# A change to a kernel

A Trainium2 kernel in Tile. Each change is traced through the code before it is run; then its result is given, and at the end why.

## The inputs

From the reference program:

~~~python
D_MODEL = 2048
BATCH = 1
SEQ = 1024
DEPTH = 1
D_MIX = D_MODEL
D_ATTN = D_MIX // 2
D_POOL = D_MIX - D_ATTN
HEAD_DIM = 128
N_HEADS = D_ATTN // HEAD_DIM
ROPE_DIM = HEAD_DIM // 4
ROPE_THETA = 500000.0
DILATED_PATTERNS = ((128, 1), (512, 4), (2048, 16))
POOL_WINDOWS = (2, 4, 8, 16)
N_POOL_GROUPS = len(POOL_WINDOWS)
POOL_GROUP_DIM = D_POOL // N_POOL_GROUPS
D_IN = 3 * D_ATTN + D_POOL + D_MIX
LN_EPS = 1e-5
DEEPNORM_ALPHA = (2.0 * DEPTH) ** 0.25
DEEPNORM_BETA = (8.0 * DEPTH) ** -0.25
kernel_name = "hybrid_dilated_attn_pool_deepnorm"
_drawn_inputs = setup_inputs
def setup_inputs(seed: int = 0) -> dict:
    key = jax.random.key(seed)
    ks = jax.random.split(key, 8)
    x = jax.random.normal(ks[0], (BATCH, SEQ, D_MODEL), jnp.float32)
    w_in = jax.random.normal(ks[1], (DEPTH, D_MODEL, D_IN), jnp.float32) * D_MODEL ** -0.5
    w_pool = jax.random.normal(ks[2], (DEPTH, N_POOL_GROUPS, POOL_GROUP_DIM, POOL_GROUP_DIM), jnp.float32) * POOL_GROUP_DIM ** -0.5
    pool_scale = 1.0 + 0.02 * jax.random.normal(ks[3], (DEPTH, D_POOL), jnp.float32)
    w_out = jax.random.normal(ks[4], (DEPTH, D_MIX, D_MODEL), jnp.float32) * (D_MIX ** -0.5) * DEEPNORM_BETA
    ln_gain = 1.0 + 0.02 * jax.random.normal(ks[5], (DEPTH, D_MODEL), jnp.float32)
    ln_bias = 0.02 * jax.random.normal(ks[6], (DEPTH, D_MODEL), jnp.float32)
    return {"x": x, "w_in": w_in, "w_pool": w_pool, "pool_scale": pool_scale,
            "w_out": w_out, "ln_gain": ln_gain, "ln_bias": ln_bias}
def setup_inputs(seed=0):
    import zlib
    import numpy as np
    out = dict(_drawn_inputs(seed))
    spreads = {}
    factors = {}
    for name, (base, spread) in spreads.items():
        noise = np.random.default_rng([zlib.crc32(name.encode()), seed]).standard_normal(out[name].shape)
        drawn = base * np.exp(spread * noise) if base else spread * noise
        out[name] = __import__('jax').numpy.asarray(drawn.astype(out[name].dtype))
    for name, factor in factors.items():
        out[name] = (out[name] * factor).astype(out[name].dtype)
    return out
~~~

## The kernel

This version passes the check below.

~~~python
import math
from collections import deque
from contextlib import ExitStack
import concourse.bass as bass
import concourse.tile as tile
from concourse import mybir
from concourse._compat import with_exitstack
F32 = mybir.dt.float32
F32R = mybir.dt.float32r
AF = mybir.ActivationFunctionType
ALU = mybir.AluOpType
PSUM = bass.MemoryType.PSUM
DRAM = bass.MemoryType.DRAM
P = 128
S = 1024
D = 2048
KC = D // P
NH = 8
NG = 4
WINDOWS = (2, 4, 8, 16)
PAD = 16
SCALE = 128.0 ** -0.5
ALPHA = 2.0 ** 0.25
EPS = 1e-5
Q0, K0, V0, U0, G0 = 0, 8, 16, 24, 32
class Background:
    def __init__(self, rate):
        self.steps = deque()
        self.rate = rate
        self.credit = 0.0
    def add(self, fn, tag=None):
        self.steps.append((fn, tag))
    def tick(self):
        if not self.steps:
            self.credit = 0.0
            return
        self.credit += self.rate
        while self.credit >= 1.0 and self.steps:
            self.credit -= 1.0
            self.steps.popleft()[0]()
    def drain(self, tag=None):
        if tag is not None and all(t != tag for _, t in self.steps):
            return
        while self.steps:
            fn, t = self.steps.popleft()
            fn()
            if tag is not None and t == tag:
                return
@with_exitstack
def kernel_body(
    ctx: ExitStack,
    tc: tile.TileContext,
    x_t: bass.AP,
    x_n: bass.AP,
    w_in: bass.AP,
    w_pool: bass.AP,
    pool_scale: bass.AP,
    w_out: bass.AP,
    ln_gain: bass.AP,
    ln_bias: bass.AP,
    ident_in: bass.AP,
    mask_in: bass.AP,
    rope_in: bass.AP,
    cor_in: bass.AP,
    out: bass.AP,
):
    nc = tc.nc
    PE, DVE, ACT, POOL, SP = nc.tensor, nc.vector, nc.scalar, nc.gpsimd, nc.sync
    big = ctx.enter_context(tc.tile_pool(name="big", bufs=1))
    wp = ctx.enter_context(tc.tile_pool(name="wp", bufs=3))
    dram = ctx.enter_context(tc.tile_pool(name="dram", bufs=1, space=DRAM))
    ctx.enter_context(tc.manual_schedule())
    y_d = [dram.tile([P, S], F32, name=f"y_d{c}") for c in range(KC)]
    gp_d = [dram.tile([P, S], F32, name=f"gp_d{c}") for c in range(4)]
    def split(hi, lo, src):
        ACT.activation(hi, src, AF.Copy)
        DVE.tensor_tensor(out=lo, in0=src, in1=hi, op=ALU.subtract)
    class Pieces:
        def __init__(self, sources, ahead):
            self.sources = sources
            self.ahead = ahead
            self.raw = deque()
            self.ready = deque()
            self.loaded = 0
            self.made = 0
        def load(self):
            if self.loaded < len(self.sources):
                t = wp.tile([P, 512], F32, name="w_raw")
                SP.dma_start(t, self.sources[self.loaded])
                self.raw.append(t)
                self.loaded += 1
        def split(self):
            if self.made < len(self.sources):
                t = self.raw.popleft()
                hi = wp.tile([P, 512], F32R, name="w_hi")
                lo = wp.tile([P, 512], F32R, name="w_lo")
                split(hi, lo, t)
                self.ready.append((hi, lo))
                self.made += 1
                self.load()
        def start(self):
            for _ in range(self.ahead + 1):
                self.load()
        def take(self):
            while self.made < len(self.sources) and len(self.ready) < self.ahead:
                self.split()
            return self.ready.popleft()
    front = ExitStack()
    at = front.enter_context(tc.tile_pool(name="at", bufs=1))
    ps = front.enter_context(tc.tile_pool(name="ps", bufs=1, space=PSUM))
    rounds = [[V0, Q0], [K0]]
    kinds = {}
    for h in range(NH):
        kinds[Q0 + h] = ("q", h)
        kinds[K0 + h] = ("k", h)
        kinds[V0 + h] = ("v", h)
        kinds[G0 + h] = ("g", h)
        kinds[U0 + h] = ("u", h)
        kinds[G0 + NH + h] = ("p", h)
    rounds = [[G0, Q0], [V0], [K0]]
    for h in range(1, NH):
        rounds += [[G0 + h], [Q0 + h], [V0 + h], [K0 + h]]
    rounds += [[G0 + NH + c] for c in range(4)]
    rounds += [[U0 + c] for c in range(4)]
    for g in (2, 3):
        rounds += [[U0 + 2 * g], [U0 + 2 * g + 1], [G0 + NH + 2 * g], [G0 + NH + 2 * g + 1]]
    order = []
    for r in rounds:
        for pc in range(4):
            for blk in r:
                order.append((blk, pc))
    pieces = Pieces([w_in[blk, pc] for blk, pc in order], 2)
    xh, xl = [None] * KC, [None] * KC
    x_raw = deque()
    def x_load(kc):
        t = at.tile([P, S], F32, name="p_t", bufs=3)
        SP.dma_start(t, x_t[kc])
        x_raw.append(t)
    def x_split(kc):
        t = x_raw.popleft()
        xh[kc] = big.tile([P, S], F32R, name=f"h{kc}")
        xl[kc] = big.tile([P, S], F32R, name=f"l{kc}")
        split(xh[kc], xl[kc], t)
    ident = at.tile([P, P], F32, name="ident")
    mask = at.tile([P, S], F32, name="mask")
    rope = at.tile([32, 2, S], F32, name="rope")
    cor = at.tile([P, NG, PAD], F32, name="cor")
    pscale = at.tile([P, 8], F32, name="pscale")
    def small(name):
        return at.tile([P, 1], F32, name=name, bufs=4)
    bg = Background(0.62)
    heads = {}
    gates = {}
    def qk_evac(ps_t, which, h):
        hi = at.tile([P, S], F32R, name=f"{which}_hi")
        lo = at.tile([P, S], F32R, name=f"{which}_lo")
        heads[which, h] = (hi, lo)
        swap = [(i + 16) % 32 for i in range(32)]
        for f in range(2):
            c = slice(f * 512, f * 512 + 512)
            r = at.tile([32, 512], F32, name="rot")
            DVE.stream_shuffle(r, ps_t[0:32, c], swap)
            DVE.tensor_tensor(out=ps_t[0:32, c], in0=ps_t[0:32, c], in1=rope[:, 0, c], op=ALU.mult)
            DVE.tensor_tensor(out=r, in0=r, in1=rope[:, 1, c], op=ALU.mult)
            DVE.tensor_tensor(out=ps_t[0:32, c], in0=ps_t[0:32, c], in1=r, op=ALU.add)
            split(hi[:, c], lo[:, c], ps_t[:, c])
    def v_evac(ps_t, h):
        vt = at.tile([P, S], F32, name="p_t", bufs=3)
        ACT.activation(vt, ps_t, AF.Copy)
        hi = at.tile([P, 8, P], F32R, name="v_hi")
        lo = at.tile([P, 8, P], F32R, name="v_lo")
        heads["v", h] = (hi, lo)
        def turn(f):
            t = ps.tile([P, 4, P], F32, name="t_ps")
            for j in range(4):
                PE.transpose(t[:, j, :], vt[:, (4 * f + j) * P:(4 * f + j + 1) * P], ident)
            split(hi[:, 4 * f:4 * f + 4, :], lo[:, 4 * f:4 * f + 4, :], t)
        bg.add(lambda: turn(0))
        bg.add(lambda: turn(1), ("v", h))
    def attention(h):
        st = {}
        def scores(b):
            qh, ql = heads["q", h]
            kh, kl = heads["k", h]
            n = (b + 1) * P
            off = S - n
            cuts = [(0, n)] if n <= 512 else [(0, 512), (512, n)] if n != 640 else [(0, 384), (384, 640)]
            pt = at.tile([P, S], F32, name="p_t", bufs=3)
            mx = []
            qs = slice(b * P, b * P + P)
            for i, (c0, c1) in enumerate(cuts):
                s = ps.tile([P, 512], F32, name="s_ps", bufs=2)
                w = c1 - c0
                for j, (a, k) in enumerate(((qh, kh), (qh, kl), (ql, kh))):
                    PE.matmul(s[:, :w], a[:, qs], k[:, c0:c1], start=j == 0, stop=j == 2)
                m = small(f"mx{i}")
                DVE.tensor_tensor_reduce(out=pt[:, c0:c1], in0=s[:, :w], in1=mask[:, off + c0:off + c1],
                                         op0=ALU.add, op1=ALU.max, scale=1.0, scalar=-3.0e38, accum_out=m)
                mx.append(m)
            nm = small("nm")
            if len(mx) == 2:
                DVE.tensor_scalar(nm, mx[0], mx[1], -SCALE, op0=ALU.max, op1=ALU.mult)
            else:
                DVE.tensor_scalar(nm, mx[0], -SCALE, None, op0=ALU.mult)
            den = small("den")
            ACT.activation(pt[:, :n], pt[:, :n], AF.Exp, scale=SCALE, bias=nm, accum_out=den)
            rd = small("rd")
            DVE.reciprocal(rd, den)
            DVE.tensor_scalar(pt[:, :n], pt[:, :n], rd, None, op0=ALU.mult)
            st["p", b] = pt
        def turn(m, j):
            t = ps.tile([P, 2, 2, P], F32, name="t_ps")
            last = j == m
            for i in range(2):
                kc = 2 * j + i
                for e in range(2):
                    b = 2 * m + e
                    if kc > b:
                        continue
                    PE.transpose(t[:, i, e, :], st["p", b][:, kc * P:kc * P + P], ident)
            hi = at.tile([P, 2, 2, P], F32R, name="pt_hi", bufs=2)
            lo = at.tile([P, 2, 2, P], F32R, name="pt_lo", bufs=2)
            st["t", m, j] = (hi, lo)
            if last:
                split(hi[:, 0], lo[:, 0], t[:, 0])
                split(hi[:, 1, 1], lo[:, 1, 1], t[:, 1, 1])
            else:
                split(hi, lo, t)
        def values(m, j):
            vh, vl = heads["v", h]
            hi, lo = st.pop(("t", m, j))
            if j == 0:
                st["o", m] = ps.tile([P, 2, P], F32, name="o_ps")
            o = st["o", m]
            for i in range(2):
                kc = 2 * j + i
                e0 = 1 if j == m and i == 1 else 0
                for n, (a, b) in enumerate(((vh, hi), (vl, hi), (vh, lo))):
                    PE.matmul(o[:, e0:2], a[:, kc, :], b[:, i, e0:2, :],
                              start=kc == 0 and n == 0, stop=kc == 2 * m + 1 and n == 2)
            if j == m:
                y = at.tile([P, 256], F32, name="y_st", bufs=2)
                c = slice(m * 256, m * 256 + 256)
                DVE.tensor_tensor(out=y, in0=st.pop(("o", m)).rearrange("p a b -> p (a b)"),
                                  in1=gates[h][:, c], op=ALU.mult)
                SP.dma_start(y_d[h][:, c], y)
        bg.add(lambda: scores(0))
        bg.add(lambda: scores(1))
        for m in range(4):
            if m < 3:
                bg.add(lambda m=m: scores(2 * m + 2))
            else:
                bg.add(lambda: None)
            for j in range(m + 1):
                def step(m=m, j=j):
                    turn(m, j)
                    if j > 0:
                        values(m, j - 1)
                bg.add(step)
            if m < 3:
                bg.add(lambda m=m: scores(2 * m + 3), ("s", h) if m == 2 else None)
            bg.add(lambda m=m: values(m, m), ("a", h) if m == 3 else None)
    pool_st = {}
    def u_evac(ps_t, c):
        g = c // 2
        w = WINDOWS[g]
        u = at.tile([P, PAD + S], F32, name="p_t", bufs=3)
        POOL.memset(u[:, :PAD], 0.0)
        ACT.activation(u[:, PAD:], ps_t, AF.Copy)
        a = [at.tile([P, PAD + S], F32, name="p_t", bufs=3) for _ in range(2 if w > 2 else 1)]
        hi = at.tile([P, S], F32R, name="q_hi" if c % 2 == 0 else "k_hi")
        lo = at.tile([P, S], F32R, name="q_lo" if c % 2 == 0 else "k_lo")
        pool_st["c", c] = (hi, lo)
        src, k, sh = u, 0, 1
        end = PAD + S
        while sh < w:
            def shift(src=src, dst=a[k % 2], sh=sh):
                lo_c = 2 * sh - 1
                DVE.tensor_tensor(out=dst[:, lo_c:end], in0=src[:, lo_c:end],
                                  in1=src[:, lo_c - sh:end - sh], op=ALU.add)
            bg.add(shift)
            src = a[k % 2]
            k += 1
            sh *= 2
        def mean(tw=src):
            DVE.tensor_tensor(out=tw[:, PAD:2 * PAD], in0=tw[:, PAD:2 * PAD], in1=cor[:, g, :], op=ALU.mult)
            DVE.scalar_tensor_tensor(out=tw[:, PAD:], in0=tw[:, PAD:], scalar=1.0 / w, in1=u[:, PAD:],
                                     op0=ALU.mult, op1=ALU.subtract)
        def parts(tw=src):
            split(hi, lo, tw[:, PAD:])
        bg.add(mean)
        bg.add(parts, ("u", c))
        if c % 2 == 1:
            pool_project(g)
    def pool_project(g):
        def weights():
            t = wp.tile([P, 512], F32, name="y_raw")
            SP.dma_start(t, w_pool[g])
            hi = at.tile([P, 512], F32R, name="pt_hi", bufs=2)
            lo = at.tile([P, 512], F32R, name="pt_lo", bufs=2)
            split(hi, lo, t)
            pool_st["w", g] = (hi, lo)
        bg.steps.appendleft((weights, None))
        for d in range(2):
            if g < 2:
                def fetch(c=2 * g + d):
                    pool_st["g", c] = at.tile([P, S], F32, name="p_t", bufs=3)
                    SP.dma_start(pool_st["g", c], gp_d[c])
                bg.add(fetch)
            for f in range(2):
                def proj(d=d, f=f):
                    if f == 0:
                        pool_st["o", 2 * g + d] = at.tile([P, S], F32, name="gate", bufs=2)
                    po = pool_st["o", 2 * g + d]
                    wh, wl = pool_st["w", g]
                    t = ps.tile([P, 512], F32, name="s_ps", bufs=2)
                    cs = slice(f * 512, f * 512 + 512)
                    for c in range(2):
                        uh, ul = pool_st["c", 2 * g + c]
                        ws = slice(c * 256 + d * P, c * 256 + d * P + P)
                        for n, (a, b) in enumerate(((wh, uh), (wh, ul), (wl, uh))):
                            PE.matmul(t, a[:, ws], b[:, cs], start=c == 0 and n == 0, stop=c == 1 and n == 2)
                    DVE.tensor_scalar(po[:, cs], t, pscale[:, 2 * g + d:2 * g + d + 1], None, op0=ALU.mult)
                bg.add(proj, ("po", 2 * g + d) if f == 1 else None)
            if g < 2:
                bg.add(lambda d=d: pool_gate(2 * g + d, None))
    def pool_gate(c, ps_t):
        if ps_t is None:
            t = pool_st.pop(("g", c))
        else:
            t = at.tile([P, S], F32, name="p_t", bufs=3)
            ACT.activation(t, ps_t, AF.Silu)
        DVE.tensor_tensor(out=t, in0=t, in1=pool_st.pop(("o", c)), op=ALU.mult)
        SP.dma_start(y_d[NH + c], t)
    def evac(blk, ps_t):
        kind, i = kinds[blk]
        if kind in "qk":
            if i > 0:
                bg.drain(("s", i - 1))
            qk_evac(ps_t, kind, i)
            if kind == "k":
                attention(i)
        elif kind == "v":
            if i > 0:
                bg.drain(("a", i - 1))
            v_evac(ps_t, i)
        elif kind == "g":
            gates[i] = at.tile([P, S], F32, name="gate", bufs=2)
            ACT.activation(gates[i], ps_t, AF.Silu)
        elif kind == "p":
            if i < 4:
                t = at.tile([P, S], F32, name="gate", bufs=2)
                ACT.activation(t, ps_t, AF.Silu)
                SP.dma_start(gp_d[i], t)
            else:
                bg.drain(("po", i))
                pool_gate(i, ps_t)
        else:
            bg.drain()
            u_evac(ps_t, i)
    for kc in range(3):
        x_load(kc)
        if kc == 0:
            pieces.start()
    SP.dma_start(ident, ident_in)
    SP.dma_start(rope, rope_in)
    SP.dma_start(mask, mask_in)
    SP.dma_start(cor, cor_in)
    SP.dma_start(pscale, pool_scale)
    for r, blocks in enumerate(rounds):
        tiles = [ps.tile([P, S], F32, name="mm_ps", bufs=2) for _ in blocks]
        for kc in range(KC):
            if r == 0:
                x_split(kc)
                if kc + 3 < KC:
                    x_load(kc + 3)
            if kc % 4 == 0:
                w = [pieces.take() for _ in blocks]
            for t, (wh, wl) in zip(tiles, w):
                es = slice((kc % 4) * P, (kc % 4) * P + P)
                for n, (a, b) in enumerate(((wh, xh), (wh, xl), (wl, xh))):
                    for f in range(2):
                        c = slice(f * 512, f * 512 + 512)
                        PE.matmul(t[:, c], a[:, es], b[kc][:, c], start=kc == 0 and n == 0,
                                  stop=kc == KC - 1 and n == 2)
                bg.tick()
        for blk, t in zip(blocks, tiles):
            evac(blk, t)
    bg.drain()
    front.close()
    zp = ctx.enter_context(tc.tile_pool(name="zp", bufs=1))
    ps2 = ctx.enter_context(tc.tile_pool(name="ps2", bufs=8, space=PSUM))
    gain = zp.tile([P, D], F32, name="gain")
    bias = zp.tile([P, D], F32, name="bias")
    half = zp.tile([P, 1], F32, name="half")
    POOL.memset(half, -0.5)
    pieces = Pieces([w_out[d, k] for sg in range(2) for d in range(4 - sg) for k in range(KC)], 2)
    yt, last = {}, {}
    y_raw = deque()
    def slot(k, sg, shape):
        i = k // 2 + 8 * sg
        return (big.tile(shape, F32R, name=f"h{i}"), big.tile(shape, F32R, name=f"l{i}"))
    def side_load(src):
        t = wp.tile([P, 512], F32, name="y_raw")
        SP.dma_start(t, src)
        y_raw.append(t)
    def y_load(k, sg):
        side_load(y_d[k][:, sg * 512:sg * 512 + 512])
    def side_split(tiles, k, sg):
        if k % 2 == 0:
            tiles[k // 2, sg] = slot(k, sg, [P, 2, 512])
        hi, lo = tiles[k // 2, sg]
        split(hi[:, k % 2], lo[:, k % 2], y_raw.popleft())
    zs = {}
    def z_load(st):
        z = zp.tile([P, D], F32, name="z", bufs=4)
        SP.dma_start(z, x_n[st])
        stats = zp.tile([P, 4, 6], F32, name="stats", bufs=4)
        zs[st] = (z, stats)
    def residual(st, d, t):
        z, stats = zs[st]
        c = slice(d * 512, d * 512 + 512)
        DVE.scalar_tensor_tensor(out=z[:, c], in0=z[:, c], scalar=ALPHA, in1=t, op0=ALU.mult, op1=ALU.add)
        DVE.bn_stats(out=stats[:, d, :], in_=z[:, c])
    def norm(st):
        z, stats = zs[st]
        mv = zp.tile([P, 2], F32, name="mv", bufs=2)
        DVE.bn_aggr(out=mv, in_=stats)
        rs = zp.tile([P, 1], F32, name="rs", bufs=2)
        DVE.tensor_scalar(rs, mv[:, 1:2], EPS, None, op0=ALU.add)
        POOL.tensor_tensor(out=rs, in0=rs, in1=half, op=ALU.pow)
        for f in range(4):
            c = slice(f * 512, f * 512 + 512)
            DVE.scalar_tensor_tensor(out=z[:, c], in0=z[:, c], scalar=mv[:, 0:1], in1=gain[:, c],
                                     op0=ALU.subtract, op1=ALU.mult)
            DVE.scalar_tensor_tensor(out=z[:, c], in0=z[:, c], scalar=rs, in1=bias[:, c],
                                     op0=ALU.mult, op1=ALU.add)
            if f % 2 == 1:
                c = slice(f * 512 - 512, f * 512 + 512)
                SP.dma_start(out[st * P:st * P + P, c], z[:, c])
    def mm3(o, k, st, wh, wl):
        hi, lo = yt[k // 2, st // 4]
        ss = slice((st % 4) * P, (st % 4) * P + P)
        for n, (a, b) in enumerate(((hi, wh), (hi, wl), (lo, wh))):
            PE.matmul(o, a[:, k % 2, ss], b, start=k == 0 and n == 0, stop=k == KC - 1 and n == 2)
    pieces.start()
    for k in range(3):
        y_load(k, 0)
    for sg in range(2):
        for d in range(4 - sg):
            tiles = [ps2.tile([P, 512], F32, name="o2") for _ in range(4)]
            for k in range(KC):
                if sg == 0 and d == 0:
                    side_split(yt, k, 0)
                    if k + 3 < KC:
                        y_load(k + 3, 0)
                    if k == 3:
                        SP.dma_start(gain, bass.AP(tensor=ln_gain.tensor, offset=ln_gain.offset, ap=[[0, P], [1, D]]))
                        SP.dma_start(bias, bass.AP(tensor=ln_bias.tensor, offset=ln_bias.offset, ap=[[0, P], [1, D]]))
                    if k >= 4 and k % 2 == 0 and k < 12:
                        z_load(k // 2 - 2)
                if sg == 0 and d == 2:
                    y_load(k, 1)
                    if k >= 2:
                        side_split(yt, k - 2, 1)
                if sg == 0 and d == 3 and k < 2:
                    side_split(yt, KC - 2 + k, 1)
                if sg == 1 and d >= 1 and k % 2 == 0:
                    n = k // 2 + 8 * (d - 1)
                    side_load(w_out[3, n])
                    if n >= 1:
                        side_split(last, n - 1, 0)
                wh, wl = pieces.take()
                for i in range(4):
                    mm3(tiles[i], k, 4 * sg + i, wh, wl)
            for i in range(4):
                residual(4 * sg + i, d, tiles[i])
        if sg == 0:
            for i in range(4):
                norm(i)
                z_load(4 + i)
    side_split(last, KC - 1, 0)
    for st in range(4, 8):
        t = ps2.tile([P, 512], F32, name="o2")
        for k in range(KC):
            wh, wl = last[k // 2, 0]
            mm3(t, k, st, wh[:, k % 2], wl[:, k % 2])
        residual(st, 3, t)
        norm(st)
def _constants(np):
    half = 16
    inv = (np.float32(500000.0) ** (-(np.float32(2.0) * np.arange(half, dtype=np.float32)) / np.float32(32))).astype(np.float32)
    ang = (np.arange(S, dtype=np.float32)[:, None] * inv[None, :]).astype(np.float32).astype(np.float64)
    cos = np.cos(ang).T.astype(np.float32)
    sin = np.sin(ang).T.astype(np.float32)
    rope = np.stack([np.concatenate([cos, cos]), np.concatenate([-sin, sin])], axis=1)
    dist = np.arange(P)[:, None] - np.arange(S)[None, :] + (S - P)
    count = (((dist >= 0) & (dist <= 128)).astype(np.int64) + ((dist >= 0) & (dist <= 512) & (dist % 4 == 0))
             + ((dist >= 0) & (dist % 16 == 0)))
    mask = np.where(count > 0, np.log(np.maximum(count, 1)) / SCALE, -1e30).astype(np.float32)
    cor = np.ones((P, NG, PAD), np.float32)
    for g, w in enumerate(WINDOWS):
        cor[:, g, :w] = (w / (np.arange(w) + 1.0)).astype(np.float32)
    return np.eye(P, dtype=np.float32), mask, np.ascontiguousarray(rope), cor
def kernel(**inputs):
    import numpy as np
    import concourse.bacc as _bacc
    from concourse.bass_utils import run_bass_kernel_spmd as _run
    x = np.asarray(inputs["x"])[0]
    w_in = np.asarray(inputs["w_in"])[0]
    w_pool = np.asarray(inputs["w_pool"])[0]
    w_out = np.asarray(inputs["w_out"])[0]
    ident, mask, rope, cor = _constants(np)
    host = {
        "x_t": x.T.reshape(KC, P, S),
        "x_n": x.reshape(S // P, P, D),
        "w_in": w_in.reshape(4, 4, P, 48, P).transpose(3, 0, 2, 1, 4).reshape(48, 4, P, 512),
        "w_pool": w_pool.reshape(NG, 2, P, 256).transpose(0, 2, 1, 3).reshape(NG, P, 512),
        "pool_scale": np.asarray(inputs["pool_scale"])[0].reshape(8, P).T,
        "w_out": w_out.reshape(KC, P, 4, 512).transpose(2, 0, 1, 3),
        "ln_gain": np.asarray(inputs["ln_gain"]),
        "ln_bias": np.asarray(inputs["ln_bias"]),
        "ident": ident, "mask": mask, "rope": rope, "cor": cor,
    }
    nc = _bacc.Bacc("TRN2", target_bir_lowering=False, num_devices=1, dynamic_dma_scratch_size=1024)
    arrays, args = {}, []
    for name, a in host.items():
        a = np.ascontiguousarray(a)
        arrays[f"in_{name}_dram"] = a
        args.append(nc.dram_tensor(f"in_{name}_dram", a.shape, mybir.dt.from_np(a.dtype), kind="ExternalInput").ap())
    args.append(nc.dram_tensor("out_0_dram", (S, D), F32, kind="ExternalOutput").ap())
    with tile.TileContext(nc) as tc:
        kernel_body(tc, *args)
    r = _run(nc, [arrays], core_ids=[0])
    return r.results[0]["out_0_dram"].reshape(1, S, D)
~~~

## The check

Each version is built for the chip and then run in the instruction-level simulator with its race detector on. The run must end, and the outputs must be finite and agree with the reference within bounds. A version can fail by a data race, a semaphore race, a deadlock, NaN or inf, wrong values, a read of memory that it has not written, or a refusal by the build. The simulator fills memory that was never written with NaN and refuses most reads of bytes that still belong to an earlier tile. Tile gives a tile its slot at its first write; tiles of one tag take their slots in the order in which the code first writes them, while other ready work may be reordered; a deadlock over slots is found when the kernel is built.

## Change 1, to the kernel above

~~~diff
--- before.py
+++ after.py
@@ -28,9 +28,20 @@
         self.steps = deque()
         self.rate = rate
         self.credit = 0.0
+        self.held = []
+    def later(self, fn, ticks):
+        self.held.append([ticks, fn])
+    def flush(self):
+        for _, fn in self.held:
+            fn()
+        self.held = []
     def add(self, fn, tag=None):
         self.steps.append((fn, tag))
     def tick(self):
+        for h in self.held:
+            h[0] -= 1
+        while self.held and self.held[0][0] <= 0:
+            self.held.pop(0)[1]()
         if not self.steps:
             self.credit = 0.0
             return
@@ -67,7 +78,7 @@
     nc = tc.nc
     PE, DVE, ACT, POOL, SP = nc.tensor, nc.vector, nc.scalar, nc.gpsimd, nc.sync
     big = ctx.enter_context(tc.tile_pool(name="big", bufs=1))
-    wp = ctx.enter_context(tc.tile_pool(name="wp", bufs=3))
+    wp = ctx.enter_context(tc.tile_pool(name="wp", bufs=1))
     dram = ctx.enter_context(tc.tile_pool(name="dram", bufs=1, space=DRAM))
     ctx.enter_context(tc.manual_schedule())
     y_d = [dram.tile([P, S], F32, name=f"y_d{c}") for c in range(KC)]
@@ -76,39 +87,44 @@
         ACT.activation(hi, src, AF.Copy)
         DVE.tensor_tensor(out=lo, in0=src, in1=hi, op=ALU.subtract)
     class Pieces:
-        def __init__(self, sources, ahead):
+        def __init__(self, sources, n_raw, n_split):
             self.sources = sources
-            self.ahead = ahead
+            self.n_raw = n_raw
+            self.n_split = n_split
             self.raw = deque()
             self.ready = deque()
             self.loaded = 0
             self.made = 0
+            self.done = 0
         def load(self):
             if self.loaded < len(self.sources):
-                t = wp.tile([P, 512], F32, name="w_raw")
+                t = wp.tile([P, 512], F32, name="w_raw", bufs=self.n_raw)
                 SP.dma_start(t, self.sources[self.loaded])
                 self.raw.append(t)
                 self.loaded += 1
         def split(self):
             if self.made < len(self.sources):
                 t = self.raw.popleft()
-                hi = wp.tile([P, 512], F32R, name="w_hi")
-                lo = wp.tile([P, 512], F32R, name="w_lo")
+                hi = wp.tile([P, 512], F32R, name="w_hi", bufs=self.n_split)
+                lo = wp.tile([P, 512], F32R, name="w_lo", bufs=self.n_split)
                 split(hi, lo, t)
                 self.ready.append((hi, lo))
                 self.made += 1
                 self.load()
         def start(self):
-            for _ in range(self.ahead + 1):
+            for _ in range(self.n_raw):
                 self.load()
+        def fill(self):
+            while self.made < len(self.sources) and self.made - self.done < self.n_split:
+                self.split()
         def take(self):
-            while self.made < len(self.sources) and len(self.ready) < self.ahead:
-                self.split()
+            self.fill()
             return self.ready.popleft()
-    front = ExitStack()
-    at = front.enter_context(tc.tile_pool(name="at", bufs=1))
-    ps = front.enter_context(tc.tile_pool(name="ps", bufs=1, space=PSUM))
-    rounds = [[V0, Q0], [K0]]
+        def retire(self):
+            self.done += 1
+    ps = ctx.enter_context(tc.tile_pool(name="ps", bufs=1, space=PSUM))
+    at_stack = ExitStack()
+    at = at_stack.enter_context(tc.tile_pool(name="at", bufs=1))
     kinds = {}
     for h in range(NH):
         kinds[Q0 + h] = ("q", h)
@@ -117,7 +133,7 @@
         kinds[G0 + h] = ("g", h)
         kinds[U0 + h] = ("u", h)
         kinds[G0 + NH + h] = ("p", h)
-    rounds = [[G0, Q0], [V0], [K0]]
+    rounds = [[V0, G0, Q0], [K0]]
     for h in range(1, NH):
         rounds += [[G0 + h], [Q0 + h], [V0 + h], [K0 + h]]
     rounds += [[G0 + NH + c] for c in range(4)]
@@ -129,18 +145,22 @@
         for pc in range(4):
             for blk in r:
                 order.append((blk, pc))
-    pieces = Pieces([w_in[blk, pc] for blk, pc in order], 2)
+    sources = [w_in[blk, pc] for blk, pc in order]
+    sources += [w_out[d, k] for sg in range(2) for d in range(4 - sg) for k in range(KC)]
+    pieces = Pieces(sources, 3, 4)
     xh, xl = [None] * KC, [None] * KC
     x_raw = deque()
     def x_load(kc):
         t = at.tile([P, S], F32, name="p_t", bufs=3)
-        SP.dma_start(t, x_t[kc])
+        for c in ((slice(0, 512), slice(512, 1024)) if kc == 0 else (slice(0, S),)):
+            SP.dma_start(t[:, c], x_t[kc][:, c])
         x_raw.append(t)
     def x_split(kc):
         t = x_raw.popleft()
         xh[kc] = big.tile([P, S], F32R, name=f"h{kc}")
         xl[kc] = big.tile([P, S], F32R, name=f"l{kc}")
-        split(xh[kc], xl[kc], t)
+        for c in ((slice(0, 512), slice(512, 1024)) if kc == 0 else (slice(0, S),)):
+            split(xh[kc][:, c], xl[kc][:, c], t[:, c])
     ident = at.tile([P, P], F32, name="ident")
     mask = at.tile([P, S], F32, name="mask")
     rope = at.tile([32, 2, S], F32, name="rope")
@@ -151,22 +171,31 @@
     bg = Background(0.62)
     heads = {}
     gates = {}
-    def qk_evac(ps_t, which, h):
+    def qk_evac(halves, which, h):
         hi = at.tile([P, S], F32R, name=f"{which}_hi")
         lo = at.tile([P, S], F32R, name=f"{which}_lo")
         heads[which, h] = (hi, lo)
         swap = [(i + 16) % 32 for i in range(32)]
+        cols = [slice(0, 512), slice(512, 1024)]
+        rot = at.tile([32, S], F32, name="rot")
+        def swapped():
+            for t, c in zip(halves, cols):
+                DVE.stream_shuffle(rot[:, c], t[0:32], swap)
+        def cosine():
+            for t, c in zip(halves, cols):
+                DVE.tensor_tensor(out=t[0:32], in0=t[0:32], in1=rope[:, 0, c], op=ALU.mult)
+                POOL.tensor_tensor(out=rot[:, c], in0=rot[:, c], in1=rope[:, 1, c], op=ALU.mult)
+        def total(f):
+            t = halves[f][0:32]
+            DVE.tensor_tensor(out=t, in0=t, in1=rot[:, cols[f]], op=ALU.add)
+            ACT.activation(hi[:, cols[f]], halves[f], AF.Copy)
+        def rest(f):
+            DVE.tensor_tensor(out=lo[:, cols[f]], in0=halves[f], in1=hi[:, cols[f]], op=ALU.subtract)
+        return [swapped, cosine, lambda: total(0), lambda: (total(1), rest(0)), lambda: rest(1)]
+    def v_evac(halves, h):
+        vt = at.tile([P, S], F32, name="p_t", bufs=3)
         for f in range(2):
-            c = slice(f * 512, f * 512 + 512)
-            r = at.tile([32, 512], F32, name="rot")
-            DVE.stream_shuffle(r, ps_t[0:32, c], swap)
-            DVE.tensor_tensor(out=ps_t[0:32, c], in0=ps_t[0:32, c], in1=rope[:, 0, c], op=ALU.mult)
-            DVE.tensor_tensor(out=r, in0=r, in1=rope[:, 1, c], op=ALU.mult)
-            DVE.tensor_tensor(out=ps_t[0:32, c], in0=ps_t[0:32, c], in1=r, op=ALU.add)
-            split(hi[:, c], lo[:, c], ps_t[:, c])
-    def v_evac(ps_t, h):
-        vt = at.tile([P, S], F32, name="p_t", bufs=3)
-        ACT.activation(vt, ps_t, AF.Copy)
+            ACT.activation(vt[:, f * 512:f * 512 + 512], halves[f], AF.Copy)
         hi = at.tile([P, 8, P], F32R, name="v_hi")
         lo = at.tile([P, 8, P], F32R, name="v_lo")
         heads["v", h] = (hi, lo)
@@ -239,11 +268,13 @@
                     PE.matmul(o[:, e0:2], a[:, kc, :], b[:, i, e0:2, :],
                               start=kc == 0 and n == 0, stop=kc == 2 * m + 1 and n == 2)
             if j == m:
-                y = at.tile([P, 256], F32, name="y_st", bufs=2)
+                if m % 2 == 0:
+                    st["y"] = at.tile([P, 512], F32, name="y_st")
+                y = st["y"][:, (m % 2) * 256:(m % 2) * 256 + 256]
                 c = slice(m * 256, m * 256 + 256)
                 DVE.tensor_tensor(out=y, in0=st.pop(("o", m)).rearrange("p a b -> p (a b)"),
                                   in1=gates[h][:, c], op=ALU.mult)
-                SP.dma_start(y_d[h][:, c], y)
+                bg.later(lambda y=y, c=c: SP.dma_start(y_d[h][:, c], y), 2)
         bg.add(lambda: scores(0))
         bg.add(lambda: scores(1))
         for m in range(4):
@@ -261,16 +292,19 @@
                 bg.add(lambda m=m: scores(2 * m + 3), ("s", h) if m == 2 else None)
             bg.add(lambda m=m: values(m, m), ("a", h) if m == 3 else None)
     pool_st = {}
-    def u_evac(ps_t, c):
+    def u_evac(halves, c):
         g = c // 2
         w = WINDOWS[g]
         u = at.tile([P, PAD + S], F32, name="p_t", bufs=3)
         POOL.memset(u[:, :PAD], 0.0)
-        ACT.activation(u[:, PAD:], ps_t, AF.Copy)
+        for f in range(2):
+            ACT.activation(u[:, PAD + f * 512:PAD + f * 512 + 512], halves[f], AF.Copy)
         a = [at.tile([P, PAD + S], F32, name="p_t", bufs=3) for _ in range(2 if w > 2 else 1)]
-        hi = at.tile([P, S], F32R, name="q_hi" if c % 2 == 0 else "k_hi")
-        lo = at.tile([P, S], F32R, name="q_lo" if c % 2 == 0 else "k_lo")
-        pool_st["c", c] = (hi, lo)
+        if g < 2:
+            def fetch():
+                pool_st["g", c] = at.tile([P, S], F32, name="gate", bufs=2)
+                SP.dma_start(pool_st["g", c], gp_d[c])
+            bg.add(fetch)
         src, k, sh = u, 0, 1
         end = PAD + S
         while sh < w:
@@ -287,6 +321,9 @@
             DVE.scalar_tensor_tensor(out=tw[:, PAD:], in0=tw[:, PAD:], scalar=1.0 / w, in1=u[:, PAD:],
                                      op0=ALU.mult, op1=ALU.subtract)
         def parts(tw=src):
+            hi = at.tile([P, S], F32R, name="q_hi" if c % 2 == 0 else "k_hi")
+            lo = at.tile([P, S], F32R, name="q_lo" if c % 2 == 0 else "k_lo")
+            pool_st["c", c] = (hi, lo)
             split(hi, lo, tw[:, PAD:])
         bg.add(mean)
         bg.add(parts, ("u", c))
@@ -294,23 +331,18 @@
             pool_project(g)
     def pool_project(g):
         def weights():
-            t = wp.tile([P, 512], F32, name="y_raw")
+            t = at.tile([P, 512], F32, name="y_st", bufs=1)
             SP.dma_start(t, w_pool[g])
             hi = at.tile([P, 512], F32R, name="pt_hi", bufs=2)
             lo = at.tile([P, 512], F32R, name="pt_lo", bufs=2)
             split(hi, lo, t)
             pool_st["w", g] = (hi, lo)
-        bg.steps.appendleft((weights, None))
+        bg.add(weights)
         for d in range(2):
-            if g < 2:
-                def fetch(c=2 * g + d):
-                    pool_st["g", c] = at.tile([P, S], F32, name="p_t", bufs=3)
-                    SP.dma_start(pool_st["g", c], gp_d[c])
-                bg.add(fetch)
             for f in range(2):
                 def proj(d=d, f=f):
                     if f == 0:
-                        pool_st["o", 2 * g + d] = at.tile([P, S], F32, name="gate", bufs=2)
+                        pool_st["o", 2 * g + d] = at.tile([P, S], F32, name=("v_hi", "v_lo")[d])
                     po = pool_st["o", 2 * g + d]
                     wh, wl = pool_st["w", g]
                     t = ps.tile([P, 512], F32, name="s_ps", bufs=2)
@@ -324,20 +356,24 @@
                 bg.add(proj, ("po", 2 * g + d) if f == 1 else None)
             if g < 2:
                 bg.add(lambda d=d: pool_gate(2 * g + d, None))
+    def silu(t, halves):
+        for f in range(2):
+            ACT.activation(t[:, f * 512:f * 512 + 512], halves[f], AF.Silu)
     def pool_gate(c, ps_t):
         if ps_t is None:
             t = pool_st.pop(("g", c))
         else:
-            t = at.tile([P, S], F32, name="p_t", bufs=3)
-            ACT.activation(t, ps_t, AF.Silu)
+            t = at.tile([P, S], F32, name="gate", bufs=2)
+            silu(t, ps_t)
         DVE.tensor_tensor(out=t, in0=t, in1=pool_st.pop(("o", c)), op=ALU.mult)
-        SP.dma_start(y_d[NH + c], t)
+        bg.later(lambda: SP.dma_start(y_d[NH + c], t), 2)
     def evac(blk, ps_t):
         kind, i = kinds[blk]
         if kind in "qk":
             if i > 0:
                 bg.drain(("s", i - 1))
-            qk_evac(ps_t, kind, i)
+            for fn in reversed(qk_evac(ps_t, kind, i)):
+                bg.steps.appendleft((fn, None))
             if kind == "k":
                 attention(i)
         elif kind == "v":
@@ -346,76 +382,105 @@
             v_evac(ps_t, i)
         elif kind == "g":
             gates[i] = at.tile([P, S], F32, name="gate", bufs=2)
-            ACT.activation(gates[i], ps_t, AF.Silu)
+            silu(gates[i], ps_t)
         elif kind == "p":
             if i < 4:
                 t = at.tile([P, S], F32, name="gate", bufs=2)
-                ACT.activation(t, ps_t, AF.Silu)
-                SP.dma_start(gp_d[i], t)
+                silu(t, ps_t)
+                bg.later(lambda: SP.dma_start(gp_d[i], t), 3)
             else:
                 bg.drain(("po", i))
                 pool_gate(i, ps_t)
         else:
-            bg.drain()
+            if i == 0:
+                bg.drain()
+            else:
+                bg.drain(("u", i - 1))
             u_evac(ps_t, i)
-    for kc in range(3):
+    pieces.load()
+    x_load(0)
+    pieces.load()
+    pieces.load()
+    for kc in range(1, 3):
         x_load(kc)
-        if kc == 0:
-            pieces.start()
-    SP.dma_start(ident, ident_in)
-    SP.dma_start(rope, rope_in)
-    SP.dma_start(mask, mask_in)
-    SP.dma_start(cor, cor_in)
-    SP.dma_start(pscale, pool_scale)
+    def constants():
+        SP.dma_start(ident, ident_in)
+        SP.dma_start(rope, rope_in)
+        SP.dma_start(mask, mask_in)
+        SP.dma_start(cor, cor_in)
+        SP.dma_start(pscale, pool_scale)
+    yt, last = {}, {}
+    y_raw = deque()
+    def slot(k, sg):
+        i = k // 2 + 8 * sg
+        return (big.tile([P, 2, 512], F32R, name=f"h{i}"), big.tile([P, 2, 512], F32R, name=f"l{i}"))
+    def side_load(src, tag):
+        pool = at if tag == "p_t" else zp
+        t = pool.tile([P, 512], F32, name=tag, bufs=3)
+        SP.dma_start(t, src)
+        y_raw.append(t)
+    def y_load(k, sg, tag):
+        side_load(y_d[k][:, sg * 512:sg * 512 + 512], tag)
+    def side_split(tiles, k, sg):
+        if k % 2 == 0:
+            tiles[k // 2, sg] = slot(k, sg)
+        hi, lo = tiles[k // 2, sg]
+        split(hi[:, k % 2], lo[:, k % 2], y_raw.popleft())
+    def halves_of(t):
+        return [t[:, 0:512], t[:, 512:1024]]
+    pieces.split()
+    x_split(0)
     for r, blocks in enumerate(rounds):
-        tiles = [ps.tile([P, S], F32, name="mm_ps", bufs=2) for _ in blocks]
+        tiles = []
+        if r >= len(rounds) - 12:
+            bg.rate = 1.0
+        for i in range(len(blocks)):
+            if r == 0 and i == 0:
+                tiles.append([ps.tile([P, 512], F32, name="t_ps"), ps.tile([P, 512], F32, name="o_ps")])
+            elif i < 2:
+                tiles.append(halves_of(ps.tile([P, S], F32, name="mm_ps", bufs=2)))
+            else:
+                tiles.append([ps.tile([P, 512], F32, name="s_ps", bufs=2) for _ in range(2)])
         for kc in range(KC):
-            if r == 0:
-                x_split(kc)
-                if kc + 3 < KC:
-                    x_load(kc + 3)
             if kc % 4 == 0:
                 w = [pieces.take() for _ in blocks]
+            if r == 0:
+                for n in ((1, 2) if kc == 0 else (kc + 2,)):
+                    if n < KC:
+                        x_split(n)
+                    if n + 2 < KC:
+                        x_load(n + 2)
+                if kc == 8:
+                    constants()
+            if r == len(rounds) - 1 and kc in (9, 12):
+                y_load((kc - 9) // 3, 0, "p_t")
+            if r == len(rounds) - 1 and kc in (12, 15):
+                side_split(yt, (kc - 12) // 3, 0)
             for t, (wh, wl) in zip(tiles, w):
                 es = slice((kc % 4) * P, (kc % 4) * P + P)
                 for n, (a, b) in enumerate(((wh, xh), (wh, xl), (wl, xh))):
                     for f in range(2):
                         c = slice(f * 512, f * 512 + 512)
-                        PE.matmul(t[:, c], a[:, es], b[kc][:, c], start=kc == 0 and n == 0,
+                        PE.matmul(t[f], a[:, es], b[kc][:, c], start=kc == 0 and n == 0,
                                   stop=kc == KC - 1 and n == 2)
+                if kc % 4 == 3:
+                    pieces.retire()
+                    pieces.fill()
                 bg.tick()
         for blk, t in zip(blocks, tiles):
             evac(blk, t)
     bg.drain()
-    front.close()
-    zp = ctx.enter_context(tc.tile_pool(name="zp", bufs=1))
-    ps2 = ctx.enter_context(tc.tile_pool(name="ps2", bufs=8, space=PSUM))
-    gain = zp.tile([P, D], F32, name="gain")
-    bias = zp.tile([P, D], F32, name="bias")
-    half = zp.tile([P, 1], F32, name="half")
-    POOL.memset(half, -0.5)
-    pieces = Pieces([w_out[d, k] for sg in range(2) for d in range(4 - sg) for k in range(KC)], 2)
-    yt, last = {}, {}
-    y_raw = deque()
-    def slot(k, sg, shape):
-        i = k // 2 + 8 * sg
-        return (big.tile(shape, F32R, name=f"h{i}"), big.tile(shape, F32R, name=f"l{i}"))
-    def side_load(src):
-        t = wp.tile([P, 512], F32, name="y_raw")
-        SP.dma_start(t, src)
-        y_raw.append(t)
-    def y_load(k, sg):
-        side_load(y_d[k][:, sg * 512:sg * 512 + 512])
-    def side_split(tiles, k, sg):
-        if k % 2 == 0:
-            tiles[k // 2, sg] = slot(k, sg, [P, 2, 512])
-        hi, lo = tiles[k // 2, sg]
-        split(hi[:, k % 2], lo[:, k % 2], y_raw.popleft())
+    bg.flush()
+    def banks(n):
+        if n % 2:
+            return [h for _ in range(2) for h in halves_of(ps.tile([P, S], F32, name="mm_ps", bufs=2))]
+        return ([ps.tile([P, 512], F32, name="s_ps", bufs=2) for _ in range(2)]
+                + [ps.tile([P, 512], F32, name="t_ps"), ps.tile([P, 512], F32, name="o_ps")])
     zs = {}
     def z_load(st):
-        z = zp.tile([P, D], F32, name="z", bufs=4)
+        z = zp.tile([P, D], F32, name="z", bufs=6)
         SP.dma_start(z, x_n[st])
-        stats = zp.tile([P, 4, 6], F32, name="stats", bufs=4)
+        stats = zp.tile([P, 4, 6], F32, name="stats", bufs=6)
         zs[st] = (z, stats)
     def residual(st, d, t):
         z, stats = zs[st]
@@ -425,11 +490,12 @@
     def norm(st):
         z, stats = zs[st]
         mv = zp.tile([P, 2], F32, name="mv", bufs=2)
-        DVE.bn_aggr(out=mv, in_=stats)
         rs = zp.tile([P, 1], F32, name="rs", bufs=2)
-        DVE.tensor_scalar(rs, mv[:, 1:2], EPS, None, op0=ALU.add)
-        POOL.tensor_tensor(out=rs, in0=rs, in1=half, op=ALU.pow)
-        for f in range(4):
+        def moments():
+            DVE.bn_aggr(out=mv, in_=stats)
+            DVE.tensor_scalar(rs, mv[:, 1:2], EPS, None, op0=ALU.add)
+            POOL.tensor_tensor(out=rs, in0=rs, in1=half, op=ALU.pow)
+        def scaled(f):
             c = slice(f * 512, f * 512 + 512)
             DVE.scalar_tensor_tensor(out=z[:, c], in0=z[:, c], scalar=mv[:, 0:1], in1=gain[:, c],
                                      op0=ALU.subtract, op1=ALU.mult)
@@ -437,56 +503,77 @@
                                      op0=ALU.mult, op1=ALU.add)
             if f % 2 == 1:
                 c = slice(f * 512 - 512, f * 512 + 512)
-                SP.dma_start(out[st * P:st * P + P, c], z[:, c])
+                bg.later(lambda: SP.dma_start(out[st * P:st * P + P, c], z[:, c]), 3)
+        return [moments] + [lambda f=f: scaled(f) for f in range(4)]
     def mm3(o, k, st, wh, wl):
         hi, lo = yt[k // 2, st // 4]
         ss = slice((st % 4) * P, (st % 4) * P + P)
         for n, (a, b) in enumerate(((hi, wh), (hi, wl), (lo, wh))):
             PE.matmul(o, a[:, k % 2, ss], b, start=k == 0 and n == 0, stop=k == KC - 1 and n == 2)
-    pieces.start()
-    for k in range(3):
-        y_load(k, 0)
+        bg.tick()
+    bg.rate = 0.5
+    y_load(2, 0, "p_t")
     for sg in range(2):
         for d in range(4 - sg):
-            tiles = [ps2.tile([P, 512], F32, name="o2") for _ in range(4)]
+            tiles = banks(4 * sg + d)
             for k in range(KC):
                 if sg == 0 and d == 0:
-                    side_split(yt, k, 0)
                     if k + 3 < KC:
-                        y_load(k + 3, 0)
-                    if k == 3:
-                        SP.dma_start(gain, bass.AP(tensor=ln_gain.tensor, offset=ln_gain.offset, ap=[[0, P], [1, D]]))
-                        SP.dma_start(bias, bass.AP(tensor=ln_bias.tensor, offset=ln_bias.offset, ap=[[0, P], [1, D]]))
-                    if k >= 4 and k % 2 == 0 and k < 12:
-                        z_load(k // 2 - 2)
+                        y_load(k + 3, 0, "p_t")
+                    if k >= 2:
+                        side_split(yt, k, 0)
                 if sg == 0 and d == 2:
-                    y_load(k, 1)
+                    y_load(k, 1, "y_raw")
                     if k >= 2:
                         side_split(yt, k - 2, 1)
                 if sg == 0 and d == 3 and k < 2:
                     side_split(yt, KC - 2 + k, 1)
                 if sg == 1 and d >= 1 and k % 2 == 0:
                     n = k // 2 + 8 * (d - 1)
-                    side_load(w_out[3, n])
+                    side_load(w_out[3, n], "y_raw")
                     if n >= 1:
                         side_split(last, n - 1, 0)
                 wh, wl = pieces.take()
                 for i in range(4):
                     mm3(tiles[i], k, 4 * sg + i, wh, wl)
+                pieces.retire()
+            if sg == 0 and d == 0:
+                at_stack.close()
+                zp = ctx.enter_context(tc.tile_pool(name="zp", bufs=1))
+                gain = zp.tile([P, D], F32, name="gain")
+                bias = zp.tile([P, D], F32, name="bias")
+                half = zp.tile([P, 1], F32, name="half")
+                POOL.memset(half, -0.5)
+                for i in range(4):
+                    bg.add(lambda i=i: z_load(i))
+                    for _ in range(3):
+                        bg.add(lambda: None)
+                for t, src in ((gain, ln_gain), (bias, ln_bias)):
+                    bg.later(lambda t=t, src=src: SP.dma_start(
+                        t, bass.AP(tensor=src.tensor, offset=src.offset, ap=[[0, P], [1, D]])), 70)
             for i in range(4):
-                residual(4 * sg + i, d, tiles[i])
+                bg.add(lambda i=i, d=d, sg=sg, t=tiles[i]: residual(4 * sg + i, d, t))
         if sg == 0:
+            z_load(4)
+            z_load(5)
             for i in range(4):
-                norm(i)
-                z_load(4 + i)
+                for fn in norm(i):
+                    bg.add(fn)
+                if i < 2:
+                    bg.add(lambda i=i: z_load(6 + i))
     side_split(last, KC - 1, 0)
+    pool4 = banks(7) + banks(6)
     for st in range(4, 8):
-        t = ps2.tile([P, 512], F32, name="o2")
+        t = pool4[st - 4]
         for k in range(KC):
             wh, wl = last[k // 2, 0]
             mm3(t, k, st, wh[:, k % 2], wl[:, k % 2])
+        bg.drain()
         residual(st, 3, t)
-        norm(st)
+        for fn in norm(st):
+            bg.add(fn)
+    bg.drain()
+    bg.flush()
 def _constants(np):
     half = 16
     inv = (np.float32(500000.0) ** (-(np.float32(2.0) * np.arange(half, dtype=np.float32)) / np.float32(32))).astype(np.float32)
~~~

### Trace

1. Hunks in order.
- `Background`: adds `held`, `later`, `flush`; `tick` fires held calls first.
- `wp` bufs 1; `Pieces` takes `n_raw`, `n_split`, with `fill` and `retire`.
- `ps` opens for the whole kernel; `at` moves to `at_stack`.
- Round 0 is `[V0, G0, Q0]`; the `w_out` sources join the `w_in` list; x chunk 0 is loaded and split in halves.
- `qk_evac` becomes five steps, `rot` is [32, S], one multiply goes to POOL.
- `y_st` becomes one [P,512] tile, with deferred stores.
- `u_evac`, `pool_project`, `pool_gate`: fetches use `gate`, weights use `y_st`, projections use `v_hi`/`v_lo`.
- `evac`: halves, deferred stores, narrower drains.
- Main loop: round 0 uses t_ps, o_ps, mm_ps, s_ps; y loads begin in the last round.
- Output phase: `banks`, z bufs 6, background residuals and norms, `at` closed after d=0.

2. SBUF. big: 32 × 4096 = 131072. wp: (3+4+4) × 2048 = 22528. at: p_t 12480, ident 512, mask 4096, rope 8192, cor 256, pscale 32, small tiles about 640, q/k 16384, rot 4096, v 8192, pt 8192, y_st 2048, gate 8192: 73312. The total is 226912. Beforehand wp was 24576 and rot 2048, so the total was the same 226912. The limit is 229376 less the 1024 of scratch. zp: gain, bias and six z are 65536, y_raw 6144, the rest under 1 KiB, so below `at`, whose space it takes. Closed.

3. PSUM: mm_ps 2×2 banks, s_ps 2, t_ps 1, o_ps 1: eight. Round 0 holds V in t_ps/o_ps, G in one mm_ps, Q in s_ps. `v_evac` copies V out before `turn(0)` writes a new t_ps. Q's five steps run in the K0 round, before `scores(0)`. Closed.

4. Weights. `fill` splits while `made - done < 4`, and w_hi has 4 slots. In round 0 four are made and three popped; three `retire` calls at kc=3 allow three more, leaving four ready at kc=4. A slot is reused only after the matmuls of its retired piece were written. The second phase takes 7 × 16 = 112 pieces, the number of w_out sources appended. Closed.

5. Operands of `qk_evac`. `POOL.tensor_tensor` has rot and rope, both SBUF, 32 partitions. The Trainium skill's PSUM page bars GpSimd from PSUM and allows VectorE one PSUM tensor input. `total` has PSUM `t` and SBUF rot; `rest` has PSUM halves and SBUF hi. Legal.

6. Does a deferred y store outlive its slot? After K_h the queue holds 5 + 23 steps at 0.62 per tick. The G round runs 9, the Q round 10, including `values(1,1)` with three further steps after it, so its two ticks elapse. The q drain runs `step(2,2)` and `scores(7)`. The V round runs five q steps, then `values(2,2)`, the first write of the new y_st, after the older stores. `values(3,3)` writes the other half of that tile. Closed.

7. Do drained items protect q/k/v slots? `("s", i-1)` drains scores before q_hi is rewritten, and `("a", i-1)` drains values before v_hi is. Q's steps finish early in the V round, before K reuses that mm_ps tile. Closed.

8. Gates. Silu of P1 finds gates[7] still needed by `values(2,2)`. P0's gate tile is stored at tick 3 of P1's round, so its slot is free for P1. Later fetches for c=0..3 follow the gp_d stores, which fire in the next round. Closed.

9. Pool steps at rate 1.0. U1 queues 11 steps, U3 12, U5 10, U7 11, each within 16 ticks. Names resolve: `hi`, `lo` are made in `parts`, before `proj`. y_st for w_pool comes after the attention stores. v_hi/v_lo are free once head 7 has ended. Three p_t tiles serve u and a; the drain to `("u", i-1)` ends their earlier use. Closed.

10. Early y. At kc=12 of the last round `side_split(yt, 0, 0)` writes h0; its x data is last read at kc=0 of that round. y_d[0] and y_d[1] are long stored. `bg.flush()` issues every remaining y_d store before the later loads. Closed.

11. p_t in d=0. At k=2 `y_load(k + 3, ...)` precedes `side_split(yt, k, 0)`: y2, y3, y4 are live and y5 wants a fourth slot of three. Is it a cycle? The load sits on SP; the split of y2 is on ACT and DVE, needs y2 (already loaded) and h1 (last read at kc=1), and nothing behind y5. The load only waits. It closes with work on other engines proceeding.

12. `at_stack.close()` comes after all y splits with p_t, and background steps using `at` were drained. `zp` is used by queued `z_load` and by the y_raw loads at d=2, after its creation. gain and bias load 70 ticks later, in d=2, before the norms of sg=1. Closed.

13. z slots. At the start of sg=1 steps run at even ticks: residuals 2–8, moments 10, scaled 12–18, `z_load(6)` at 20. The store of z0's second half is held at 18 for 3 ticks and is written at 21. With z0..z5 live, `z_load(6)` needs z0's slot, and the releasing store is written after it, both on SP. Does it lock? Strict SP trace order would close a cycle. By the stated rule, only first writes within a tag keep their order, and other ready work may be reordered. The store reads z0, makes no first write of a tile and is ready after `scaled(3)`, so it can pass the blocked load. What `manual_schedule` restricts is not in the printed lines. `z_load(7)` has the same shape. This stays the open risk.

14. Last phase. `pool4` begins with `banks(7)`, four mm_ps halves; indices 0..3 use only those. The n=5 residuals that read mm_ps ran during d=2. `bg.drain()` precedes each direct residual, so z6 and z7 exist and the d order is complete. The final drain and flush issue all remaining output stores. Closed.

15. Values: the same products and reductions are computed; only the engine of one multiply and the buffers change. No unwritten column is read. The riskiest access is `z_load(6)` against z0's held store; the stated reordering closes it. Should SP instead be held to trace order, a build deadlock comes first. The forecast is a pass with that reservation.

Verdict before the run: it passes the check (chance of passing: 66 in 100).

### Result

The version deadlocked.

~~~text
DeadlockException: Deadlock detected!
Tile z_10706 (needed by I-10707, InstDMACopy from kernel.py::482) is waiting for a slot of tag 'z' (without tag= or offset=, a tile's tag is its name) of pool 'zp' (bufs=6); all of that tag's slots are held by z_10578, z_10581, z_9602, z_9641, z_9680, z_9719.
If the tiles on a line above must be live at the same time, raise bufs= for their tag or give some of them another tag.
  line 619, in kernel: with tile.TileContext(nc) as tc:
~~~

## Trying a fix

Step 13 found this fault. z_10706 is z6, and I-10707 its load at tick 20; z_9602 is z0, whose second-half store waits until tick 21, behind that load on SP. z_10578 and z_10581 are z4 and z5. The z7 load repeats the slip.

~~~diff
--- before.py
+++ after.py
@@ -561,4 +561,5 @@
                     bg.add(fn)
                 if i < 2:
+                    bg.add(lambda: None)
                     bg.add(lambda i=i: z_load(6 + i))
     side_split(last, KC - 1, 0)
~~~

The empty step moves `z_load(6)` to tick 22, after the z0 store at 21; `z_load(7)` goes to 36, after the z1 store at 35. The queue grows from 26 to 28 steps, within the 32 that 64 ticks run, so the residuals of z6 and z7 still follow their loads. No space is added. What remains is a fault in numbers or races that the deadlock hid. Chance of passing: 88 in 100.

The patched version passed the check.

The run confirms that the deadlock is gone and that none hid behind it; the patched version was not run on a chip. The patch cures the fault: each load is now written one tick after the store that frees its slot. No run tested either load alone. It gives up two steps of lead for the z7 load and one for the z6 load. The residuals of z6 and z7 follow their loads because `Background` runs its steps in the order in which they were added, and not because 28 steps fit within 32. Holding the stores for 2 ticks instead of 3 would also order them.

## Why change 1 failed

The deciding rule is that under `tc.manual_schedule()` work on one engine is not moved past an earlier blocked instruction there. It likely follows from `tc.manual_schedule()`, whose limits are not printed; the message shows the blocked load but does not name the store. Before the change, `norm(i)` wrote its stores directly and `z_load(4 + i)` came after it, so program order placed each slot's last reader ahead of the load that reused the slot.

On a chip. The build stops while the instructions are being ordered, so no program exists and nothing reaches a chip.

The trace in hindsight. Step 13 went wrong. It wrote that strict SP order "would close a cycle", then held that the store "can pass the blocked load", while calling the point "the open risk". That assumed reordering inside one engine's queue. The printed `ctx.enter_context(tc.manual_schedule())` was the warning.

The remark on `z_load(7)` holds: z1's last store would come at tick 33, after that load at 32. The patched version writes them at 35 and 36.

Step 11 closed correctly, because the releasing splits are on ACT and DVE and not on SP. Step 15 repeated step 13's assumption and settled the case on it with "the stated reordering closes it", so the forecast of a pass was wrong.

To carry over. When the last use of a tile is deferred by ticks under `tc.manual_schedule()`, compare the tick at which it is written with the tick of the first write that needs the slot. If that first write comes earlier on the same engine, and no other slot of the tag can become free without work behind it, count it as a build deadlock.
